# A change to a kernel

A Trainium2 kernel in raw Bass. Each change is traced through the code before it is run; then its result is given, and at the end why.

## The inputs

From the reference program:

~~~python
D_MODEL = 1024
BATCH = 1
SEQ = 4096
DEPTH = 1
DEC_BATCH = 8
DEC_SEQ = 8
PAST_LEN = 1024
PAGE_SIZE = 128
HEAD_DIM = 64
ROT_DIM = HEAD_DIM // 4
ROPE_THETA = 500000.0
EPS = 1e-6
A_HEADS = 6
A_KV_HEADS = 2
DILATED_PATTERNS = ((128, 1), (512, 4), (2048, 16))
WIN_MAX = max(w for w, _ in DILATED_PATTERNS)
B_HEADS = 6
B_KV_HEADS = 2
IDX_HEADS = 8
IDX_DIM = 64
TOPK_MAX = 256
Q_BLOCK = 128
C_HEADS = 4
MEM_LEN = 256
A_Q = A_HEADS * HEAD_DIM
A_KV = A_KV_HEADS * HEAD_DIM
B_Q = B_HEADS * HEAD_DIM
B_KV = B_KV_HEADS * HEAD_DIM
C_Q = C_HEADS * HEAD_DIM
MIX_WIDTH = A_Q + B_Q + C_Q
SPLIT_SIZES = (A_Q, A_KV, A_KV, A_Q, B_Q, B_KV, B_KV, IDX_HEADS * IDX_DIM, IDX_DIM, IDX_HEADS, B_Q, C_Q, C_Q)
SPLIT_POINTS = tuple(int(v) for v in np.cumsum(SPLIT_SIZES)[:-1])
IN_WIDTH = sum(SPLIT_SIZES)
kernel_name = 'hymba_dilated_dsa_memory_step'
_drawn_inputs = setup_inputs
def setup_inputs(seed: int = 0) -> dict:
    key = jax.random.key(seed)
    ks = jax.random.split(key, 20)
    f32 = jnp.float32
    n_pages = PAST_LEN // PAGE_SIZE
    n_phys = (DEC_BATCH * n_pages * 5) // 4
    lw = min(WIN_MAX, PAST_LEN)
    nrm = lambda k, shape, scale=1.0: jax.random.normal(k, shape, f32) * scale
    page_table = jax.random.permutation(ks[10], n_phys)[: DEC_BATCH * n_pages].reshape(DEC_BATCH, n_pages).astype(jnp.int32)
    return {
        'x_prompt': nrm(ks[0], (BATCH, SEQ, D_MODEL)),
        'x_sample': nrm(ks[1], (DEC_BATCH, DEC_SEQ, D_MODEL)),
        'mem_prompt': nrm(ks[2], (BATCH, MEM_LEN, D_MODEL)),
        'cache_win_k': nrm(ks[3], (DEPTH, DEC_BATCH, lw, A_KV_HEADS, HEAD_DIM)),
        'cache_win_v': nrm(ks[4], (DEPTH, DEC_BATCH, lw, A_KV_HEADS, HEAD_DIM)),
        'cache_dsa_k': nrm(ks[5], (DEPTH, n_phys, PAGE_SIZE, B_KV_HEADS, HEAD_DIM)),
        'cache_dsa_v': nrm(ks[6], (DEPTH, n_phys, PAGE_SIZE, B_KV_HEADS, HEAD_DIM)),
        'cache_idx_k': nrm(ks[7], (DEPTH, n_phys, PAGE_SIZE, IDX_DIM)),
        'cache_mem_k': nrm(ks[8], (DEPTH, DEC_BATCH, MEM_LEN, C_HEADS, HEAD_DIM)),
        'cache_mem_v': nrm(ks[9], (DEPTH, DEC_BATCH, MEM_LEN, C_HEADS, HEAD_DIM)),
        'page_table': page_table,
        'g_in': 1.0 + nrm(ks[11], (DEPTH, D_MODEL), 0.01),
        'w_in': nrm(ks[12], (DEPTH, D_MODEL, IN_WIDTH), D_MODEL ** -0.5),
        'w_out': nrm(ks[13], (DEPTH, MIX_WIDTH, D_MODEL), MIX_WIDTH ** -0.5),
        'g_mem': 1.0 + nrm(ks[14], (DEPTH, D_MODEL), 0.01),
        'w_mem_kv': nrm(ks[15], (DEPTH, D_MODEL, 2 * C_Q), D_MODEL ** -0.5),
        'g_final': 1.0 + nrm(ks[16], (D_MODEL,), 0.01),
    }
def setup_inputs(seed=0):
    import zlib
    import numpy as np
    out = dict(_drawn_inputs(seed))
    spreads = {}
    factors = {'g_in': 5.516, 'g_mem': 5.765, 'g_final': 5.715}
    for name, (base, spread) in spreads.items():
        noise = np.random.default_rng([zlib.crc32(name.encode()), seed]).standard_normal(out[name].shape)
        drawn = base * np.exp(spread * noise) if base else spread * noise
        out[name] = __import__('jax').numpy.asarray(drawn.astype(out[name].dtype))
    for name, factor in factors.items():
        out[name] = (out[name] * factor).astype(out[name].dtype)
    return out
~~~

## The kernel

This version passes the check below. Parts that the changes do not touch are left out, as marked.

~~~python
from contextlib import ExitStack
import numpy as np
import concourse.bass as bass
from concourse import mybir
F32 = mybir.dt.float32
BF16 = mybir.dt.bfloat16
U16 = mybir.dt.uint16
I32 = mybir.dt.int32
ALU = mybir.AluOpType
ACT = mybir.ActivationFunctionType
AX = mybir.AxisListType
P = 128
D = 1024
SEQ = 4096
NT = SEQ // P
NSEQ = 8
TDEC = 8
NDEC = NSEQ * TDEC
PAST = 1024
# ... lines 20 to 22 left out
MEM = 256
# ... lines 24 to 28 left out
NEG = -1.0e30
# ... lines 30 to 34 left out
T_IQ, T_AQ, T_BQ, T_CQ, T_AK, T_BK, T_IK, T_N = 0, 4, 7, 10, 12, 13, 14, 15
TW = T_N * P
ROT = 16
WINDOW = 2048
PATTERNS = ((128, 1), (512, 4), (2048, 16))
def project_memory(nc, ins, outs, scr):
    with ExitStack() as ctx:
        def sb(name, shape, dt=F32):
            return ctx.enter_context(nc.sbuf_tensor("m_" + name, shape, dt))
# ... lines 44 to 63 left out
        def _(sp):
# ... lines 65 to 78 left out
        def _(act):
# ... lines 80 to 89 left out
        def _(dve):
# ... lines 91 to 105 left out
        def _(pe):
# ... lines 107 to 123 left out
def project_tokens(nc, ins, outs, scr):
    NLAST = NT // 2
    with ExitStack() as ctx:
        def sb(name, shape, dt=F32):
            return ctx.enter_context(nc.sbuf_tensor("t_" + name, shape, dt))
        def sem(name):
            return ctx.enter_context(nc.semaphore("t_" + name))
# ... lines 131 to 148 left out
        const_in, w_in_s = sem("const_in"), sem("w_in")
# ... lines 150 to 159 left out
        def heads(p, a, n, b=None):
# ... lines 161 to 165 left out
        def _(sp):
            def load(u, p, t, sample=False):
                src = ins["x_sample"] if sample else ins["x_prompt"][bass.ts(t, P), :]
                rows = NDEC if sample else P
                sp.dma_start(x[0:rows, p, :], src).then_inc(x_in[p], 16)
            def store(u, p, t, sample=False):
                rows = NDEC if sample else P
                sp.wait_ge(roped, 2 * u + p + 1)
                at = bass.ts(t, P)
# ... lines 175 to 190 left out
            def step(u, p, t, ahead):
# ... lines 192 to 218 left out
        def _(act):
# ... lines 220 to 251 left out
            def step(u, p, start=False, prev=None, ahead=None):
# ... lines 253 to 273 left out
        def _(dve):
# ... lines 275 to 287 left out
            def rotate(u, p, t):
                dve.wait_ge(z_out, NZ * (2 * u + p + 1))
                dve.wait_ge(const_in, 48)
                dve.tensor_copy(cs[:, p, :], rope[:, bass.ds(t, 1), :]).then_inc(cs_done, 1)
                dve.wait_ge(cs_done, 2 * u + p + 1)
                for pair, part in ((True, 0), (False, 16)):
# ... lines 294 to 307 left out
                    last = dve.tensor_tensor(cut(tb, 8, 16), cut(v, 0, 8), trig(24, 32), ALU.mult)
                    last.then_inc(rope_step, 1)
# ... lines 310 to 323 left out
            def gates(u, p):
# ... lines 325 to 329 left out
                for s, (a, n) in zip((0, 384, 768), ((AG, 384), (BG, 384), (CG, 256))):
                    last = dve.tensor_tensor(z[:, p, a:a + n], z[:, p, a:a + n], sig[:, s:s + n], ALU.mult)
                last.then_inc(gated, 1)
            def step(prev=None, prev_t=None, ahead=None, start=False, x_start=False):
# ... lines 334 to 344 left out
            dve.wait_ge(const_in, 48)
# ... lines 346 to 362 left out
        def _(pe):
# ... lines 364 to 384 left out
            def tile(u, p, prev=None, ahead=None, start=False, prev_start=False):
                pe.wait_ge(xT_ready, 2 * (2 * u + p) + 2)
                for c, (a, n) in enumerate(ZCHUNKS):
                    if c == 2 and prev:
                        turn_z(*prev, start=prev_start)
                    if c == 5 and ahead:
                        turn_x(*ahead)
                    if not (start and c < 2):
                        pe.wait_ge(z_out, NZ * (2 * u + p) + c - 1)
                    for k in range(KD):
                        mm = pe.matmul(zp[(NZ * p + c) % 2][:, 0:n], xT[:, p, k, :], w[:, k, a:a + n],
                                       start=(k == 0), stop=(k == KD - 1))
                    mm.then_inc(z_ready, 1)
            pe.wait_ge(const_in, 48)
# ... lines 399 to 407 left out
class Tally:
    def __init__(self, sem, credit, per, tiles):
        self.sem, self.credit, self.per = sem, credit, per
        self.base = [credit + sum(p * n for p, n in zip(per[:g], tiles[:g])) for g in range(len(per))]
    def at(self, g, j, k):
        if isinstance(j, int):
            return self.base[g] + j * self.per[g] + k
        return j * self.per[g] + (self.base[g] + k)
class Attend:
    def __init__(self, kind, head, chunks):
        self.kind, self.head, self.chunks = kind, head, chunks
        if kind == "C":
            self.slot, self.half, self.out = T_CQ + head // 2, head % 2, (12 + head) * HD
        else:
            self.slot, self.half = (T_AQ if kind == "A" else T_BQ) + head % 3, head // 3
            self.out = (head if kind == "A" else 6 + head) * HD
# ... lines 424 to 456 stand in the diff
        def sb(name, shape, dt=F32):
            return ctx.enter_context(nc.sbuf_tensor(f"{tag}_{name}", shape, dt))
        def tally(name, credit, per):
            return Tally(ctx.enter_context(nc.semaphore(f"{tag}_{name}")), credit, [per(g) for g in groups], tiles)
        io["open"](ctx, sb)
        ident, q_sb = io["ident"], io["q"]
        S = sb("S", [R, 2, SW])
        PT = sb("PT", [P, 2, 4, ptw])
        o_sb = sb("o", [R, D])
# ... lines 466 to 470 left out
        zero_bias = sb("zero_bias", [R, MEM])
        if topk:
            X = sb("X", [R, W])
            relu = sb("relu", [R, 4, 512])
            Y = sb("Y", [R, W])
# ... lines 476 to 482 stand in the diff
            ranks = sb("ranks", [R, 8])
            top8 = sb("top8", [R, 8])
            pick = sb("pick", [R, 8])
        SC = [ctx.enter_context(nc.psum_tensor(f"{tag}_SC{i}", [P, 512], F32)) for i in range(4)]
        TP = [ctx.enter_context(nc.psum_tensor(f"{tag}_TP{i}", [P, 4, R], F32)) for i in range(2)]
        OP = [ctx.enter_context(nc.psum_tensor(f"{tag}_OP{i}", [P, 512], F32)) for i in range(2)]
        n_heads = lambda g: len(g.heads)
        n_att = lambda g: g.n_att
        s_ready = tally("s_ready", 1, lambda g: g.s_all)
        relu_ready = tally("relu_ready", 1, lambda g: g.n_idx)
        idx_added = tally("idx_added", 4, lambda g: g.n_idx)
        s_biased = tally("s_biased", 1, n_att)
        max_ready = tally("max_ready", 1, n_heads)
        exp_done = tally("exp_done", 1, n_heads)
        p_turned = tally("p_turned", 1, n_att)
        pT_ready = tally("pT_ready", 2, n_att)
# ... lines 499 to 524 stand in the diff
            else:
                with eng.Fori(0, groups[g].tiles) as j:
                    body(g, j)
# ... lines 528 to 534 stand in the diff
                pool.memset(PT[:, :, :, :], 0.0).then_inc(set_up, 1)
            else:
                pool.sem_inc(set_up, 1)
        @block.sync
        def _(sp):
            if topk:
                sp.dma_start(pow2[:, :], io["pow2"][0:R, :]).then_inc(const_in, 16)
                sp.dma_start(ranks[:, :], io["ranks"][0:R, :]).then_inc(const_in, 16)
            else:
                sp.sem_inc(const_in, 32)
            io["sync"](sp, sems, o_sb)
        @block.tensor
        def _(pe):
            def bank_free(g, j, n):
                G = groups[g]
                m = n - 4
                if m < 0:
                    wait(pe, s_biased, g, j, 0)
                elif m < G.n_idx:
                    wait(pe, relu_ready, g, j, m + 1)
                else:
                    wait(pe, s_biased, g, j, m - G.n_idx + 1)
            def scores(kind, slot, half, c0, w, bank):
                for n in range(nseq):
                    mm = pe.matmul(bank[0:R, 0:w], io["query"](kind, slot, half, n), io["key"](kind, slot, half, n, c0, w),
                                   start=(n == 0), stop=(n == nseq - 1))
                mm.then_inc(s_ready.sem, 1)
# ... lines 562 to 570 stand in the diff
                    bank_free(g, j, n)
                    scores(A.kind, A.slot, A.half, c0, w, SC[n % 4])
            def values(g, j, a, i):
                G = groups[g]
                A = G.heads[a]
                n = G.first[a] + i
                c0, w = A.chunks[i]
                if i == 0:
                    wait(pe, o_out, g, j, a - 1)
                wait(pe, pT_ready, g, j, n + 1)
# ... lines 581 to 588 left out
            def head_values(g, j, a):
                G = groups[g]
                A = G.heads[a]
                wait(pe, exp_done, g, j, a + 1)
                for i, (c0, w) in enumerate(A.chunks):
                    n = G.first[a] + i
                    wait(pe, pT_ready, g, j, n - 1)
# ... lines 596 to 600 left out
                    if i:
                        values(g, j, a, i - 1)
                values(g, j, a, len(A.chunks) - 1)
            def tile(g, j):
# ... lines 605 to 616 stand in the diff
                    head_values(g, j, a)
# ... lines 618 to 625 stand in the diff
            def head(g, j, a):
                G = groups[g]
                A = G.heads[a]
                n_cols = sum(w for _, w in A.chunks)
                wait(act, max_ready, g, j, a + 1)
                act.activation(S[:, a % 2, 0:n_cols], S[:, a % 2, 0:n_cols], ACT.Exp, bias=negm[:, a % 2:a % 2 + 1],
                               accum_out=lsum[:, a % 2:a % 2 + 1]).then_inc(exp_done.sem, 1)
                for i, (c0, w) in enumerate(A.chunks):
                    n = G.first[a] + i
                    wait(act, pv_done, g, j, n - 1)
                    wait(act, p_turned, g, j, n + 1)
                    nb = w // P
                    if nseq == 1:
                        src, dst = TP[n % 2][:, 0:nb, :], PT[:, n % 2, 0:nb, :]
                    else:
                        src = TP[n % 2][:, 0:nb, :].rearrange("p b (n t) -> p b n t", n=nseq)
                        dst = PT[:, n % 2, 0:nb, :].rearrange("p b (n x) -> p b n x", n=nseq)[:, :, :, 0:R // nseq]
# ... lines 643 to 649 stand in the diff
                act.activation(o_sb[:, A.out:A.out + HD], OP[a % 2][0:R, 0:HD], ACT.Copy,
# ... lines 651 to 658 stand in the diff
                for a in range(len(G.heads)):
# ... lines 660 to 666 stand in the diff
        def _(dve):
            def c(i):
                return col[:, i:i + 1]
            RMIN, RMAX, RANGE, MID, MARGIN, CNT, STEP, HI, LO, KTH, RK, FEW, MANY, T1, CUT, C2, REST, FLOOR, BIG = range(19)
            def head(g, j, a):
# ... lines 672 to 678 stand in the diff
                    if i == 0:
                        wait(dve, p_turned, g, j, G.first[a - 1] if a >= 2 else 0)
                    wait(dve, s_ready, g, j, G.n_idx + n + 1)
                    dve.sem_inc(passed, 1)
                    bias = {"A": io["biasA"], "B": biasB if topk else None, "C": zero_bias}[A.kind]
                    dve.tensor_tensor_reduce(S[:, a % 2, c0 - base:c0 - base + w], SC[(G.n_idx + n) % 4][0:R, 0:w],
                                             bias[:, c0 - base:c0 - base + w], SCALE, FAR, ALU.add, ALU.max,
                                             mc[:, a % 2, i:i + 1]).then_inc(s_biased.sem, 1)
                wait(dve, s_biased, g, j, G.first[a + 1])
# ... lines 688 to 690 left out
            def inverse(g, j, a):
                wait(dve, exp_done, g, j, a + 1)
                if a >= 2:
                    wait(dve, o_out, g, j, a - 1)
                else:
                    wait(dve, o_out, g, j, 0)
# ... lines 697 to 703 stand in the diff
                    ins.then_inc(step.sem, 1)
# ... lines 705 to 721 stand in the diff
                    wait(dve, causal_in, g, j, 16)
                    link(dve.tensor_tensor(X[:, L - lastw:L], X[:, L - lastw:L], io["causal"], ALU.add))
                    link(dve.tensor_reduce(c(RMAX), X[:, 0:L], AX.X, ALU.max))
                    link(dve.tensor_tensor(c(RANGE), c(RMAX), c(RMIN), ALU.subtract))
# ... lines 726 to 730 left out
                def rounds(k0, k1):
                    for k in range(k0, k1):
                        link(dve.tensor_scalar(GE[:, 0:L], X[:, 0:L], c(MID), None, ALU.is_ge, ALU.add,
                                               accum_out=c(CNT)))
# ... lines 735 to 747 stand in the diff
                    dve.tensor_scalar(c(MANY), c(RK), 8.0, None, ALU.is_gt)
                    link(dve.tensor_scalar(pick[:, :], ranks[:, :], c(RK), None, ALU.is_equal))
                    link(dve.tensor_tensor_reduce(pick[:, :], pick[:, :], top8[:, :], 1.0, 0.0, ALU.mult, ALU.add,
                                                  c(KTH)))
# ... lines 752 to 761 stand in the diff
                    link(dve.tensor_scalar(biasB[:, 0:L], biasB[:, 0:L], 1.0, -NEG, ALU.subtract, ALU.mult))
                    link(dve.tensor_tensor(biasB[:, L - lastw:L], biasB[:, L - lastw:L], io["causal"], ALU.add))
                    assert lk[0] == LINKS, lk
# ... lines 765 to 790 stand in the diff
        for name, shape in (("akT", [P, SEQ]), ("bkT", [P, SEQ]), ("ikT", [P, SEQ]), ("av", [P, NT, P]),
                            ("bv", [P, NT, P]), ("ckT", [P, 2, MEM]), ("cv", [P, 2, MEM]), ("ident", [P, P]),
                            ("q", [P, 12, P]), ("iw", [P, 8]), ("biasA", [P, 5 * 512]), ("causal", [P, 512])):
            t[name] = sb(name, shape)
        io.update(ident=t["ident"], q=t["q"], biasA=t["biasA"], causal=t["causal"][:, :], iw=t["iw"])
# ... lines 796 to 804 left out
    def sync(sp, sems, o_sb):
        qkT = scr["qkT"]
        def load(which, g, j):
            rows = bass.ts(TG * g + j, P)
            if which == "q":
                sp.dma_start(t["q"][:, T_IQ:T_AQ, :], qkT[rows, T_IQ * P:T_AQ * P].rearrange("p (s c) -> p s c", c=P))\
                    .then_inc(sems["q_in"].sem, 16)
            elif which == "iw":
                sp.dma_start(t["iw"][:, :], scr["iw"][rows, :]).then_inc(sems["iw_in"].sem, 16)
            elif which == "b":
                sp.dma_start(t["q"][:, T_BQ:T_CQ, :], qkT[rows, T_BQ * P:T_CQ * P].rearrange("p (s c) -> p s c", c=P))\
                    .then_inc(sems["b_in"].sem, 16)
            elif which == "a":
                sp.dma_start(t["q"][:, T_AQ:T_BQ, :], qkT[rows, T_AQ * P:T_BQ * P].rearrange("p (s c) -> p s c", c=P))\
                    .then_inc(sems["ac_in"].sem, 16)
            elif which == "c":
                sp.dma_start(t["q"][:, T_CQ:T_AK, :], qkT[rows, T_CQ * P:T_AK * P].rearrange("p (s c) -> p s c", c=P))\
                    .then_inc(sems["ac_in"].sem, 16)
            elif which == "bias":
                n = 512 * min(g + 1, 5)
                off = S0 - (512 * min(g, 4) + j * P)
                sp.dma_start(t["biasA"][:, 0:n], ins["window"][:, bass.ds(off, n)]).then_inc(sems["bias_in"].sem, 16)
            elif which == "causal":
# ... lines 828 to 852 stand in the diff
                          ("cv", outs["mem_v"].rearrange("(t p) c -> p t c", p=P))):
            dst = t[name][:, :] if name == "ident" else t[name][:, :, :]
            sp.dma_start(dst, src).then_inc(sems["const_in"], 16)
        for g in range(NG):
            rows = slice(512 * g, 512 * (g + 1))
            for name, src, c in (("ikT", qkT, T_IK * P), ("akT", qkT, T_AK * P), ("av", scr["akv"], P),
                                 ("bkT", qkT, T_BK * P), ("bv", outs["dsa_v"], 0)):
                view = src[rows, c:c + P].rearrange("(t p) c -> p t c", p=P)
                dst = (t[name][:, 4 * g:4 * g + 4, :] if name in ("av", "bv") else
# ... lines 862 to 877 stand in the diff
          "causal_width": 512}
    attend(nc, "p", P, 1, groups, io)
def attend_sampled(nc, ins, outs, scr, tag, kinds):
# ... lines 881 to 887 stand in the diff
            return ctx.enter_context(nc.sbuf_tensor(f"{tag}k_{name}", shape, dt))
        def sem(name):
            return ctx.enter_context(nc.semaphore(f"{tag}k_{name}"))
        kT = sb("kT", [P, NSEQ, KEYS])
# ... lines 892 to 897 left out
        iw = sb("iw", [R, 8])
        causal = sb("causal", [R, P])
        biasA = sb("biasA", [R, KEYS])
        io = {"open": lambda c, s: None, "ident": ident, "q": q, "biasA": biasA, "causal": causal[:, :], "iw": iw,
# ... lines 902 to 913 left out
        with ExitStack() as inner:
# ... lines 915 to 919 left out
            passed, cleared, once_in, table_in, loaded, turned, kT_ready, masked = (
                sem(n) for n in ("passed", "cleared", "once_in", "table_in", "loaded", "turned", "kT_ready", "masked"))
            block = inner.enter_context(nc.Block())
            @block.gpsimd
            def _(pool):
                pool.memset(qm[:, :, :], 0.0).then_inc(cleared, 1)
                pool.memset(v[:, :, NB - 1, :], 0.0).then_inc(cleared, 1)
                pool.memset(kT[:, :, PAST:KEYS], 0.0).then_inc(cleared, 1)
                pool.memset(kT2[:, :, PAST:KEYS] if paged else v2[:, 0:1, 0, 0:1], 0.0).then_inc(cleared, 1)
            @block.sync
            def _(sp):
# ... lines 931 to 945 left out
                def sequence(n, start):
                    if not start:
                        sp.wait_ge(turned, NBANK * n)
                        sp.sem_inc(passed, 1)
# ... lines 950 to 979 left out
            def _(pe):
# ... lines 981 to 994 left out
                pe.wait_ge(once_in, 16 * (4 + paged))
# ... lines 996 to 999 left out
            def _(dve):
                dve.wait_ge(once_in, 16 * (4 + paged))
# ... lines 1002 to 1004 left out
                with dve.Fori(0, NSEQ) as n:
                    for b in range(NBANK):
                        dve.wait_ge(turned, NBANK * n + b + 1)
                        to, c = (kT, b * 512) if b < 2 else (kT2, (b - 2) * 512)
# ... lines 1009 to 1024 stand in the diff
def project_out(nc, ins, outs, scr):
    NLAST = NT // 2
    with ExitStack() as ctx:
        def sb(name, shape, dt=F32):
            return ctx.enter_context(nc.sbuf_tensor("f_" + name, shape, dt))
        def sem(name):
            return ctx.enter_context(nc.semaphore("f_" + name))
# ... lines 1032 to 1039 left out
        const_in = sem("const_in")
# ... lines 1041 to 1054 left out
        def _(sp):
            def load(u, p, start):
                last = isinstance(u, int) and u == NLAST
                if not start:
                    sp.wait_ge(h_ready, 4 * u + 2 * p - 2)
                rows = bass.ts(2 * u + p, P)
                if last:
                    sp.dma_start(x[0:NDEC, p, :], ins["x_sample"]).then_inc(t_in[p], 16)
                    sp.dma_start(o[0:NDEC, p, :], scr["o"][SEQ:SEQ + NDEC, :]).then_inc(t_in[p], 16)
                    sp.dma_start(gate[0:NDEC, p, :], scr["gate"][SEQ:SEQ + NDEC, :]).then_inc(t_in[p], 16)
                else:
                    sp.dma_start(x[:, p, :], ins["x_prompt"][rows, :]).then_inc(t_in[p], 16)
                    sp.dma_start(o[:, p, :], scr["o"][rows, :]).then_inc(t_in[p], 16)
                    sp.dma_start(gate[:, p, :], scr["gate"][rows, :]).then_inc(t_in[p], 16)
            sp.dma_start(ident[:, :], ins["ident"]).then_inc(const_in, 16)
            load(0, 0, True)
            load(0, 1, True)
            for k in range(KD):
                sp.dma_start(w[:, k, :], ins["w_out"][k * P:(k + 1) * P, :]).then_inc(const_in, 16)
            sp.dma_start(gf[:, :], ins["g_final"].to_broadcast([P, D])).then_inc(const_in, 16)
# ... lines 1075 to 1079 left out
        def _(pool):
            def store(u, p, start):
                last = isinstance(u, int) and u == NLAST
# ... lines 1083 to 1085 left out
                else:
                    pool.dma_start(outs["y_p"][bass.ts(2 * u + p, P), :], y[:, p, :]).then_inc(stored[p], 16)
# ... lines 1088 to 1091 left out
        def _(dve):
# ... lines 1093 to 1114 left out
            dve.wait_ge(const_in, 16 * (KD + 2))
# ... lines 1116 to 1127 left out
        def _(act):
# ... lines 1129 to 1139 left out
        def _(pe):
# ... lines 1141 to 1172 left out
def shape_tables():
    f = np.float32
    half = ROT // 2
# ... lines 1176 to 1183 left out
    first = WINDOW + 3 * P
    window = weight(np.arange(P)[:, None] - np.arange(first + 512)[None, :] + first)
    u, t = np.arange(PAST + P)[None, :], (np.arange(NDEC) % TDEC)[:, None]
    window_s = np.where(u < PAST + TDEC, weight(PAST + t - u), f(NEG)).astype(f)
    causal = np.where(np.arange(512)[None, :] <= np.arange(512)[:, None], 0.0, NEG).astype(f)
    causal_s = np.where(np.arange(P)[None, :] <= t, 0.0, NEG).astype(f)
# ... lines 1190 to 1209 left out
def kernel(**inputs):
# ... lines 1211 to 1223 left out
    arrays, ins, outs, scr = {}, {}, {}, {}
    given = {name: _np.asarray(inputs[name]).reshape(shape) for name, shape in views.items()}
    given.update(shape_tables())
    for name, a in given.items():
        a = _np.ascontiguousarray(a)
        arrays[f"in_{name}"] = a
        ins[name] = nc.dram_tensor(f"in_{name}", a.shape, _mybir.dt.from_np(a.dtype), kind="ExternalInput").ap()
    for name, shape in _OUTS:
        outs[name] = nc.dram_tensor(f"out_{name}", shape, F32, kind="ExternalOutput").ap()
    for name, shape in SCRATCH.items():
        scr[name] = nc.dram_tensor(f"scr_{name}", shape, F32, kind="Internal").ap()
# ... lines 1235 to 1238 left out
~~~

## The check

Each version is built for the chip and then run in the instruction-level simulator with its race detector on. The run must end, and the outputs must be finite and agree with the reference within bounds. A version can fail by a data race, a semaphore race, a deadlock, NaN or inf, wrong values, a read of memory that it has not written, or a refusal by the build. The simulator fills memory that was never written with NaN and refuses most reads of bytes that still belong to an earlier tile. The race detector takes semaphore waits and drains, with what follows from them, as order. Queue order serves between TensorE's matmuls and transposes, except in the row-tile case below; on another engine it does not order a compute instruction's write after an earlier compute instruction's read, whatever the distance. It also counts as data races, when nothing orders them, two engines on one PSUM bank and 32-partition quadrant, reads included; two matmuls from different row tiles of one tiling mode into one bank and quadrant; and two Pool instructions in which different Q7 cores both read or both write the same 16 partitions, the cores being counted from each operand's start partition. A wait on an engine's compute instruction covers its earlier compute instructions. Most reads of SBUF or PSUM bytes last written under another tensor's name are refused, padding included.

## Change 1, to the kernel above

~~~diff
--- before.py
+++ after.py
@@ -424,33 +424,38 @@
 def spans(lo, hi):
     return [(c, min(512, hi - c)) for c in range(lo, hi, 512)]
 class Group:
-    def __init__(self, tiles, b_chunks, a_chunks, kinds):
-        self.tiles = tiles
-        self.b_chunks = b_chunks if "B" in kinds else []
-        self.width = sum(w for _, w in self.b_chunks)
+    def __init__(self, tiles, idx, b_chunks, a_chunks, kinds):
+        self.tiles, self.idx = tiles, idx
+        self.width = sum(w for _, w in idx)
         order = (0, 3, 1, 4, 2, 5)
         self.heads = []
-        if "A" in kinds:
-            self.heads += [Attend("A", h, a_chunks) for h in order]
-        if "C" in kinds:
-            self.heads += [Attend("C", h, [(0, MEM)]) for h in range(4)]
-        self.first_b = len(self.heads)
         if "B" in kinds:
             self.heads += [Attend("B", h, b_chunks) for h in order]
-        self.n_idx = 8 * len(self.b_chunks)
+        self.n_b = len(self.heads)
+        a_heads = [Attend("A", h, a_chunks) for h in order] if "A" in kinds else []
+        c_heads = [Attend("C", h, [(0, MEM)]) for h in range(4)] if "C" in kinds else []
+        while a_heads or c_heads:
+            self.heads += a_heads[:1] + c_heads[:1]
+            a_heads, c_heads = a_heads[1:], c_heads[1:]
+        self.n_idx = 8 * len(idx)
         self.first = [0]
         for a in self.heads:
             self.first.append(self.first[-1] + len(a.chunks))
         self.n_att = self.first[-1]
-        self.n_a = sum(len(a.chunks) for a in self.heads if a.kind == "A")
         self.s_all = self.n_idx + self.n_att
+        self.n_a = max([self.first[i + 1] for i, a in enumerate(self.heads) if a.kind == "A"], default=0)
+        self.s_b = self.n_idx + self.first[self.n_b]
+    def part(self, a, lo, hi, n):
+        at = lambda k: n * (self.first[k] - self.first[lo]) // (self.first[hi] - self.first[lo])
+        return (at(a), at(a + 1)) if lo <= a < hi else (0, 0)
 ROUNDS = 24
 LINKS = 6 + 3 * ROUNDS + 17
 def attend(nc, tag, R, nseq, groups, io):
     tiles = [g.tiles for g in groups]
     W = max([g.width for g in groups] + [512])
+    WB = max([sum(w for _, w in a.chunks) for g in groups for a in g.heads if a.kind == "B"] + [W])
     SW = max(sum(w for _, w in a.chunks) for g in groups for a in g.heads)
-    topk = any(g.b_chunks for g in groups)
+    topk = any(a.kind == "B" for g in groups for a in g.heads)
     lastw = io["causal_width"]
     ptw = R if nseq == 1 else nseq * (R // nseq * (nseq + 1))
     with ExitStack() as ctx:
@@ -476,7 +481,7 @@
             GE = Y[:, :].bitcast(BF16)[:, 0:W]
             GT = Y[:, :].bitcast(BF16)[:, W:2 * W]
             rank = sb("rank", [R, W], U16)
-            biasB = sb("biasB", [R, W], BF16)
+            biasB = sb("biasB", [R, WB], BF16)
             col = sb("col", [R, 24])
             wtab = sb("wtab", [R, ROUNDS + 1])
             pow2 = sb("pow2", [R, ROUNDS + 1])
@@ -499,26 +504,29 @@
         pv_done = tally("pv_done", 2, n_att)
         inv_ready = tally("inv_ready", 1, n_heads)
         o_out = tally("o_out", 2, n_heads)
-        step = tally("step", 1, lambda g: LINKS if g.b_chunks else 0)
-        q_in = tally("q_in", 16, lambda g: 16)
-        ac_in = tally("ac_in", 16, lambda g: 32)
-        b_in = tally("b_in", 16, lambda g: 16)
-        bias_in = tally("bias_in", 16, lambda g: 16)
-        causal_in = tally("causal_in", 16, lambda g: 16)
-        iw_in = tally("iw_in", 16, lambda g: 16)
-        o_stored = tally("o_stored", 16, lambda g: 16)
+        step = tally("step", 1, lambda g: LINKS if g.idx else 0)
+        q_in = tally("q_in", 16, lambda g: 16 if g.idx else 0)
+        ac_in = tally("ac_in", 16, lambda g: 32 if g.n_att > g.first[g.n_b] else 0)
+        b_in = tally("b_in", 16, lambda g: 16 if g.n_b else 0)
+        bias_in = tally("bias_in", 16, lambda g: 16 if g.n_a else 0)
+        causal_in = tally("causal_in", 16, lambda g: 16 if g.idx else 0)
+        iw_in = tally("iw_in", 16, lambda g: 16 if g.idx else 0)
+        o_stored = tally("o_stored", 16, lambda g: 32 if g.n_att > g.first[g.n_b] else 0)
+        ob_stored = tally("ob_stored", 16, lambda g: 16 if g.n_b else 0)
         const_in = ctx.enter_context(nc.semaphore(f"{tag}_const_in"))
-        keys_in = [ctx.enter_context(nc.semaphore(f"{tag}_keys_in{g}")) for g in range(len(groups))]
+        keys_in = [ctx.enter_context(nc.semaphore(f"{tag}_keys_in{g}")) for g in range(len(groups) // 2 + 1)]
         set_up = ctx.enter_context(nc.semaphore(f"{tag}_set_up"))
         passed = ctx.enter_context(nc.semaphore(f"{tag}_passed"))
         sp_passed = ctx.enter_context(nc.semaphore(f"{tag}_sp_passed"))
         copied = ctx.enter_context(nc.semaphore(f"{tag}_copied"))
         sems = dict(s_ready=s_ready, s_biased=s_biased, idx_added=idx_added, step=step, q_in=q_in, ac_in=ac_in,
-                    b_in=b_in, bias_in=bias_in, causal_in=causal_in, iw_in=iw_in, o_stored=o_stored, o_out=o_out,
+                    b_in=b_in, bias_in=bias_in, causal_in=causal_in, iw_in=iw_in, o_stored=o_stored, ob_stored=ob_stored, o_out=o_out,
                     const_in=const_in, keys_in=keys_in, copied=copied, sp_passed=sp_passed)
         block = ctx.enter_context(nc.Block())
         def wait(eng, t, g, j, k):
             eng.wait_ge(t.sem, t.at(g, j, k))
+        def index_items(G):
+            return [(2 * h2 + half, c0, w) for h2 in range(4) for c0, w in G.idx for half in range(2)]
         def over_tiles(eng, g, body):
             if groups[g].tiles == 1:
                 body(g, 0)
@@ -528,7 +536,7 @@
         @block.gpsimd
         def _(pool):
             for t in (s_ready, relu_ready, idx_added, s_biased, max_ready, exp_done, p_turned, pT_ready, pv_done,
-                      inv_ready, o_out, step, q_in, ac_in, b_in, bias_in, causal_in, iw_in, o_stored):
+                      inv_ready, o_out, step, q_in, ac_in, b_in, bias_in, causal_in, iw_in, o_stored, ob_stored):
                 pool.sem_inc(t.sem, t.credit)
             pool.memset(zero_bias[:, :], 0.0).then_inc(set_up, 1)
             if nseq > 1:
@@ -562,9 +570,9 @@
             def head_scores(g, j, a):
                 G = groups[g]
                 A = G.heads[a]
-                if a == 0:
+                if a == G.n_b:
                     wait(pe, ac_in, g, j, 32)
-                if a == G.first_b:
+                if a == 0 and G.n_b:
                     wait(pe, b_in, g, j, 16)
                 for i, (c0, w) in enumerate(A.chunks):
                     n = G.n_idx + G.first[a] + i
@@ -605,12 +613,11 @@
                 G = groups[g]
                 if G.n_idx:
                     wait(pe, q_in, g, j, 16)
-                    for h in range(8):
-                        for i, (c0, w) in enumerate(G.b_chunks):
-                            n = h * len(G.b_chunks) + i
-                            bank_free(g, j, n)
-                            scores("I", T_IQ + h // 2, h % 2, c0, w, SC[n % 4])
-                head_scores(g, j, 0)
+                    for n, (h, c0, w) in enumerate(index_items(G)):
+                        bank_free(g, j, n)
+                        scores("I", T_IQ + h // 2, h % 2, c0, w, SC[n % 4])
+                if G.heads:
+                    head_scores(g, j, 0)
                 for a in range(len(G.heads)):
                     if a + 1 < len(G.heads):
                         head_scores(g, j, a + 1)
@@ -618,8 +625,8 @@
             pe.wait_ge(const_in, io["n_const"])
             pe.wait_ge(set_up, io["n_set_up"])
             for g in range(len(groups)):
-                if io["n_keys"]:
-                    pe.wait_ge(keys_in[g], io["n_keys"])
+                if io["n_keys"] and g % 2 == 0 and g < len(groups) - 1:
+                    pe.wait_ge(keys_in[g // 2], io["n_keys"])
                 over_tiles(pe, g, tile)
         @block.scalar
         def _(act):
@@ -643,7 +650,9 @@
                     act.activation(dst, src, ACT.Copy).then_inc(pT_ready.sem, 1)
             def out(g, j, a):
                 A = groups[g].heads[a]
-                if a == 0:
+                if a == 0 and groups[g].n_b:
+                    wait(act, ob_stored, g, j, 0)
+                if a == groups[g].n_b:
                     wait(act, o_stored, g, j, 0)
                 wait(act, pv_done, g, j, groups[g].first[a + 1])
                 wait(act, inv_ready, g, j, a + 1)
@@ -651,8 +660,7 @@
                                scale=linv[:, a % 2:a % 2 + 1]).then_inc(o_out.sem, 1)
             def tile(g, j):
                 G = groups[g]
-                for n in range(G.n_idx):
-                    w = G.b_chunks[n % len(G.b_chunks)][1]
+                for n, (h, c0, w) in enumerate(index_items(G)):
                     wait(act, idx_added, g, j, n - 3)
                     wait(act, s_ready, g, j, n + 1)
                     act.activation(relu[:, n % 4, 0:w], SC[n % 4][0:R, 0:w], ACT.Relu).then_inc(relu_ready.sem, 1)
@@ -660,7 +668,8 @@
                     head(g, j, a)
                     if a:
                         out(g, j, a - 1)
-                out(g, j, len(G.heads) - 1)
+                if G.heads:
+                    out(g, j, len(G.heads) - 1)
             for g in range(len(groups)):
                 over_tiles(act, g, tile)
         @block.vector
@@ -672,7 +681,7 @@
                 G = groups[g]
                 A = G.heads[a]
                 base = A.chunks[0][0]
-                if a == 0:
+                if a == G.n_b:
                     wait(dve, bias_in, g, j, 16)
                 for i, (c0, w) in enumerate(A.chunks):
                     n = G.first[a] + i
@@ -697,7 +706,7 @@
                 dve.reciprocal(linv[:, a % 2:a % 2 + 1], lsum[:, a % 2:a % 2 + 1]).then_inc(inv_ready.sem, 1)
             def tile(g, j):
                 G = groups[g]
-                nb, L = len(G.b_chunks), G.width
+                nb, L = len(G.idx), G.width
                 lk = [0]
                 def link(ins):
                     lk[0] += 1
@@ -705,17 +714,17 @@
                     wait(dve, step, g, j, lk[0])
                 def index_scores():
                     wait(dve, iw_in, g, j, 16)
-                    for n in range(G.n_idx):
-                        h = n // nb
-                        c0, w = G.b_chunks[n % nb]
+                    last = {}
+                    for n, (h, c0, w) in enumerate(index_items(G)):
                         x, r = X[:, c0:c0 + w], relu[:, n % 4, 0:w]
                         wait(dve, relu_ready, g, j, n + 1)
-                        if h == 0:
+                        if c0 not in last:
                             dve.tensor_scalar(x, r, io["iw"][:, 0:1], None, ALU.mult).then_inc(idx_added.sem, 1)
                         else:
-                            wait(dve, idx_added, g, j, n - nb + 1)
+                            wait(dve, idx_added, g, j, last[c0] + 1)
                             dve.scalar_tensor_tensor(x, r, io["iw"][:, h:h + 1], x, ALU.mult, ALU.add)\
                                 .then_inc(idx_added.sem, 1)
+                        last[c0] = n
                     wait(dve, idx_added, g, j, G.n_idx)
                 def bracket():
                     link(dve.tensor_reduce(c(RMIN), X[:, 0:L], AX.X, ALU.min))
@@ -735,13 +744,14 @@
                         link(dve.tensor_scalar(c(STEP), c(CNT), float(TOPK), 0.5, ALU.is_ge, ALU.subtract))
                         link(dve.scalar_tensor_tensor(c(MID), c(STEP), wtab[:, k + 1:k + 2], c(MID),
                                                       ALU.mult, ALU.add))
-                def select():
+                def find_value():
                     dve.tensor_tensor(c(HI), c(MID), c(MARGIN), ALU.add)
                     link(dve.tensor_tensor(c(LO), c(MID), c(MARGIN), ALU.subtract))
                     link(dve.tensor_scalar(Y[:, 0:L], X[:, 0:L], c(HI), FAR, ALU.is_gt, ALU.mult))
                     link(dve.tensor_tensor(Y[:, 0:L], Y[:, 0:L], X[:, 0:L], ALU.add))
                     dve.sem_inc(passed, 1)
                     link(dve.max(top8[:, :], Y[:, 0:L]))
+                def find_rank():
                     link(dve.tensor_scalar(GT[:, 0:L], X[:, 0:L], c(HI), None, ALU.is_gt, ALU.add, accum_out=c(CNT)))
                     link(dve.tensor_scalar(c(RK), c(CNT), -1.0, float(TOPK), ALU.mult, ALU.add))
                     dve.tensor_scalar(c(FEW), c(RK), 8.0, None, ALU.is_le)
@@ -752,10 +762,12 @@
                     link(dve.tensor_tensor(c(KTH), c(KTH), c(FEW), ALU.mult))
                     dve.scalar_tensor_tensor(c(CUT), c(HI), c(MANY), c(KTH), ALU.mult, ALU.add)
                     link(dve.scalar_tensor_tensor(c(FLOOR), c(LO), c(MANY), c(KTH), ALU.mult, ALU.add))
+                def rank_equals():
                     dve.tensor_scalar(GT[:, 0:L], X[:, 0:L], c(CUT), None, ALU.is_gt, ALU.add, accum_out=c(C2))
                     link(dve.tensor_scalar(GE[:, 0:L], X[:, 0:L], c(FLOOR), None, ALU.is_ge))
                     link(dve.tensor_scalar(c(REST), c(C2), -1.0, float(TOPK), ALU.mult, ALU.add))
                     link(dve.tensor_tensor_scan(rank[:, 0:L], GE[:, 0:L], GT[:, 0:L], 0.0, ALU.add, ALU.subtract))
+                def make_bias():
                     link(dve.scalar_tensor_tensor(biasB[:, 0:L], rank[:, 0:L], c(REST), GT[:, 0:L],
                                                   ALU.is_le, ALU.max))
                     link(dve.tensor_tensor(biasB[:, 0:L], biasB[:, 0:L], GE[:, 0:L], ALU.mult))
@@ -765,26 +777,36 @@
                 if nb:
                     index_scores()
                     bracket()
-                n = G.first_b
-                for a in range(len(G.heads)):
-                    if nb and a == n:
-                        if n == 0:
-                            rounds(0, ROUNDS)
-                        select()
+                n_heads = len(G.heads)
+                tail = 0 if n_heads == 0 else max(G.n_b, n_heads - 4)
+                ends = (find_value, find_rank, rank_equals, make_bias)
+                for a in range(n_heads):
                     head(g, j, a)
                     if a:
                         inverse(g, j, a - 1)
-                    if nb and a < n:
-                        rounds(ROUNDS * a // n, ROUNDS * (a + 1) // n)
-                inverse(g, j, len(G.heads) - 1)
+                    if nb and a < tail:
+                        rounds(*G.part(a, 0, tail, ROUNDS))
+                    elif nb:
+                        ends[a - tail]()
+                if n_heads:
+                    inverse(g, j, n_heads - 1)
+                elif nb:
+                    rounds(0, ROUNDS)
+                    for end in ends:
+                        end()
             dve.wait_ge(const_in, io["n_const"])
             dve.wait_ge(set_up, 2)
             for g in range(len(groups)):
                 over_tiles(dve, g, tile)
 def attend_prompt(nc, ins, outs, scr):
     NG, TG = NT // 4, 4
-    groups = [Group(TG, spans(0, 512 * (g + 1)), spans(512 * max(0, g - 4), 512 * (g + 1)), "ABC")
-              for g in range(NG)]
+    upto = lambda g: spans(0, 512 * (g + 1))
+    window = lambda g: spans(512 * max(0, g - 4), 512 * (g + 1))
+    groups = []
+    for g in range(NG):
+        groups.append(Group(1, upto(g), upto(g - 1), window(g), "ABC" if g else "AC"))
+        groups.append(Group(TG - 1, upto(g), upto(g), window(g), "ABC"))
+    groups.append(Group(1, [], upto(NG - 1), [], "B"))
     t = {}
     S0 = WINDOW + 3 * P
     def opened(ctx, sb):
@@ -828,25 +850,36 @@
                 sp.dma_start(t["causal"][:, :], ins["causal"][bass.ts(j, P), :]).then_inc(sems["causal_in"].sem, 16)
         def wait(name, g, j, k):
             sp.wait_ge(sems[name].sem, sems[name].at(g, j, k))
-        def tile(g, j, nxt):
-            G = groups[g]
+        def tile(s, j, four, jt, nxt):
+            G = groups[s]
             if nxt:
-                wait("s_ready", g, j, G.n_idx)
+                wait("s_ready", s, j, G.n_idx)
                 load("q", *nxt)
-                wait("idx_added", g, j, G.n_idx)
+                wait("idx_added", s, j, G.n_idx)
                 load("iw", *nxt)
-                wait("s_ready", g, j, G.n_idx + G.first[G.first_b])
+            if G.idx:
+                if G.n_b:
+                    wait("s_ready", s, j, G.s_b)
+                load("b", four, jt)
+            if G.n_b:
+                wait("o_out", s, j, G.n_b)
+                sp.dma_start(scr["o"][bass.ts(TG * four + jt - 1, P), 384:768], o_sb[:, 384:768])\
+                    .then_inc(sems["ob_stored"].sem, 16)
+            if nxt:
+                wait("s_biased", s, j, G.n_a)
+                sp.sem_inc(sems["sp_passed"], 1)
+                load("bias", *nxt)
+                wait("s_ready", s, j, G.s_all)
                 load("a", *nxt)
                 load("c", *nxt)
-                wait("s_biased", g, j, G.n_a)
-                sp.sem_inc(sems["sp_passed"], 1)
-                load("bias", *nxt)
-                wait("step", g, j, LINKS)
+            if G.idx:
+                wait("o_out", s, j, len(G.heads))
+                for a, b in ((0, 384), (768, 1024)):
+                    sp.dma_start(scr["o"][bass.ts(TG * four + jt, P), a:b], o_sb[:, a:b])\
+                        .then_inc(sems["o_stored"].sem, 16)
+            if nxt:
+                wait("step", s, j, LINKS)
                 load("causal", *nxt)
-                wait("s_ready", g, j, G.s_all)
-                load("b", *nxt)
-            wait("o_out", g, j, len(G.heads))
-            sp.dma_start(scr["o"][bass.ts(TG * g + j, P), :], o_sb[:, :]).then_inc(sems["o_stored"].sem, 16)
         for which in ("q", "iw"):
             load(which, 0, 0)
         for name, src in (("ident", ins["ident"]), ("ckT", scr["mem_kT"].rearrange("p (h n) -> p h n", h=2)),
@@ -862,16 +895,19 @@
                        t[name][:, rows].rearrange("p (t c) -> p t c", c=P))
                 sp.dma_start(dst, view).then_inc(sems["keys_in"][g], 16)
             if g == 0:
-                for which in ("a", "c", "bias", "causal", "b"):
+                for which in ("a", "c", "bias", "causal"):
                     load(which, 0, 0)
         for i, name in enumerate(("win_k", "win_v")):
             sp.dma_start(outs[name], scr["akv"][SEQ - 2048:SEQ, i * P:(i + 1) * P]).then_inc(sems["copied"], 16)
         for g in range(NG):
-            with sp.Fori(0, TG - 1) as j:
-                tile(g, j, (g, j + 1))
-            tile(g, TG - 1, (g + 1, 0) if g + 1 < NG else None)
+            tile(2 * g, 0, g, 0, (g, 1))
+            with sp.Fori(0, TG - 2) as j:
+                tile(2 * g + 1, j, g, j + 1, (g, j + 2))
+            tile(2 * g + 1, TG - 2, g, TG - 1, (g + 1, 0) if g + 1 < NG else None)
+        tile(2 * NG, 0, NG, 0, None)
         sp.wait_ge(sems["copied"], 32)
-        sp.wait_ge(sems["o_stored"].sem, 16 + 16 * NT)
+        sp.wait_ge(sems["o_stored"].sem, 16 + 32 * NT)
+        sp.wait_ge(sems["ob_stored"].sem, 16 + 16 * NT)
     io = {"open": opened, "query": lambda kind, slot, half, n: t["q"][HD * half:HD * half + HD, slot, :],
           "key": key, "value": value, "sync": sync, "ident": None, "q": None,
           "pow2": ins["pow2"], "ranks": ins["ranks"], "n_const": 32 + 48, "n_set_up": 2, "n_keys": 80,
@@ -881,7 +917,8 @@
     R, KEYS = NDEC, PAST + P
     NB = KEYS // P
     paged = kinds == "B"
-    groups = [Group(1, spans(0, KEYS), spans(0, KEYS), kinds)]
+    keys = spans(0, KEYS)
+    groups = [Group(1, keys, [], [], ""), Group(1, [], keys, [], "B")] if paged else [Group(1, [], [], keys, kinds)]
     DIAG = NSEQ * (R // NSEQ * (NSEQ + 1))
     with ExitStack() as ctx:
         def sb(name, shape, dt=F32):
@@ -1009,16 +1046,19 @@
                         dve.tensor_copy(to[:, bass.ds(n, 1), c:c + 512].rearrange("p n c -> p (n c)"), tr[b][:, :])\
                             .then_inc(kT_ready, 1)
         def sync(sp, sems, o_sb):
-            for name, amount in (("q_in", 16), ("ac_in", 32), ("b_in", 16)):
-                sp.sem_inc(sems[name].sem, amount)
-            sp.dma_start(iw[:, :], scr["iw"][SEQ:SEQ + R, :]).then_inc(sems["iw_in"].sem, 16)
-            sp.dma_start(causal[:, :], ins["causal_s"]).then_inc(sems["causal_in"].sem, 16)
-            sp.dma_start(biasA[:, :], ins["window_s"]).then_inc(sems["bias_in"].sem, 16)
-            sp.wait_ge(sems["o_out"].sem, sems["o_out"].at(0, 0, len(groups[0].heads)))
+            for name in ("q_in", "b_in") if paged else ("ac_in",):
+                sp.sem_inc(sems[name].sem, 32)
+            if paged:
+                sp.dma_start(iw[:, :], scr["iw"][SEQ:SEQ + R, :]).then_inc(sems["iw_in"].sem, 16)
+                sp.dma_start(causal[:, :], ins["causal_s"]).then_inc(sems["causal_in"].sem, 16)
+            else:
+                sp.dma_start(biasA[:, :], ins["window_s"]).then_inc(sems["bias_in"].sem, 16)
+            last = len(groups) - 1
+            sp.wait_ge(sems["o_out"].sem, sems["o_out"].at(last, 0, len(groups[last].heads)))
             for a, b in (((384, 768),) if paged else ((0, 384), (768, 1024))):
                 sp.dma_start(scr["o"][SEQ:SEQ + R, a:b], o_sb[:, a:b]).then_inc(sems["copied"], 16)
             sp.wait_ge(sems["copied"], 16 if paged else 32)
-            for name in ("iw_in", "causal_in", "bias_in"):
+            for name in ("iw_in", "causal_in") if paged else ("bias_in",):
                 sp.wait_ge(sems[name].sem, 32)
         io.update(key=key, value=value, sync=sync)
         attend(nc, tag, R, NSEQ, groups, io)
~~~

### Trace

1. Inventory of the diff, in order.
- `Group`: separate `idx` and `b_chunks`; B heads first, then A and C interleaved; new `n_b`, `s_b`, `part`; `n_a` redefined.
- `attend`: `WB`, `topk`, and `biasB` sized `[R, WB]`.
- Tallies made conditional; `o_stored` is 32 per tile; new `ob_stored`; `keys_in` has `len(groups) // 2 + 1` entries; new `index_items`.
- Pool credits `ob_stored`.
- PE: moved waits on `ac_in` and `b_in`, new index order over `SC[n % 4]`, `keys_in` only for even g.
- ACT: `ob_stored`/`o_stored` waits, relu order, guard for no heads.
- DVE: `bias_in` at `a == G.n_b`, `last` in `index_scores`, selection split into four parts at the tail heads.
- Prompt: 17 groups, B of a tile run in the next tile; SP `tile` rewritten; final waits.
- Sampled: paged becomes two groups, one with index only and one with B only; SP increments changed.

2. Head counts. Prompt group 0 has "AC": 6+4 = 10 heads, `n_b` 0. Groups 1 to 15 have 16 heads, `n_b` 6. Group 16 has 6. All are even, so the `a % 2` slots of `S` and `OP` keep their parity across tiles, and the credits of 2 in `o_out` still mean "two heads ago".

3. `biasB`: which tile's bias does a B head read? Group 2g has B chunks `upto(g - 1)`, 512·g wide, and the tile before (group 2g-1) ran `make_bias` with L = 512·g. Widths match. The write in tile t comes at a = 15, after B heads 0 to 5 on DVE; the write follows the linked steps, and `wait(dve, step, g, j, lk[0])` waits on a later DVE instruction, which covers the earlier reads. The next tile's reads come after the last link's wait. Ordered.

4. Do the rounds sum to 24? With 16 heads, `tail` = max(6, 12) = 12 and `part(a, 0, 12, 24)` goes from 0 to 24. With 10 heads `tail` = 6, also 0 to 24. Then a - tail is 0..3, the four `ends`. The links are the same ones, regrouped, so `assert lk[0] == LINKS` keeps its count.

5. Index order. For g = 0 there is one chunk: items are h = 0,1,...,7, 8 items. For three chunks the items are (0,c0),(1,c0),(0,c1),(1,c1)... The first visit of each c0 is h = 0, which uses `iw[:, 0:1]` and writes X; h = 1 waits for `last[c0] + 1`. `n_idx` is a multiple of 8, so `relu[:, n % 4]` parity holds.

6. Prompt SP: first tile (0,0): `s_ready` 8, load q and iw for (0,1), load b for row 0, `s_biased` to `n_a`, bias, `s_all`, a and c, o stores, `step`, causal. Group 1 tile 0: PE waits `b_in` at 16+16, met by the load. `ob_stored` stores to row 0, and at group 2 (four 1, jt 0) to row 3; the last tile stores row 31. Could SP block ahead of what it feeds? Each wait is on the current tile, whose inputs were loaded in the previous one. No cycle shows. ACT's first B `out` waits `ob_stored`, and head `n_b` waits `o_stored`; final counts are 16+32·32 and 16+16·32. Those agree.

7. `keys_in`: PE waits at g = 0,2,...,14 on entries 0..7; SP loads eight. The ninth entry is unused.

8. Prompt group 16 has `n_idx` 0. Its first `bank_free` has m = -4 and waits `s_biased` at (16, 0, 0), all attention chunks of the earlier tiles. Those came through PE after the index scores, and in the previous tile the first four of them each needed one of the last four relus to free its bank; the last user of each bank is covered. Fine there, because the previous tile has heads.

9. Does the same hold in the sampled paged call? `groups = [Group(1, keys, [], [], ""), Group(1, [], keys, [], "B")]`. KEYS = 1152, spans of 512, 512, 128, so group 0 has `n_idx` = 24 and no heads: `n_att` 0. PE writes items 20, 21, 22, 23 into SC[0], SC[1], SC[2], SC[3]; item 20 waited only for `relu_ready` of item 16, item 23 for that of item 19.

10. PE then enters group 1. `if G.n_idx` is skipped, and `head_scores(1, 0, 0)` waits `b_in`: at(1,0,16) = 16 + 0 + 16 = 32; Pool's credit 16 and SP's `sem_inc` of 32 meet it early. Then chunk 0, n = 0: `bank_free` has m = -4 and does `wait(pe, s_biased, g, j, 0)`. The base for group 1 is 1 + 0·1 = 1, which is the Pool credit alone. The next chunks, n = 1 and 2, do likewise, into SC[1] and SC[2].

11. Is there another wait that would order them after ACT's `act.activation(relu[:, n % 4, 0:w], SC[n % 4][0:R, 0:w], ACT.Relu)` of items 20, 21, 22? `scores` holds matmuls and an increment only. The `keys_in` wait needs g even, and g = 1. ACT's relu n waits `s_ready` n + 1 and `idx_added` n - 3, so ACT may lag behind PE. `relu_ready` values 21 to 23 are never awaited by PE before these writes. Earlier, group 0's index scores and the score chunks of a head lay in one tile, where the branch `elif m < G.n_idx` waited on the relu; the split removes that branch for B.

12. So PE's matmul into SC[0] and ACT's read of SC[0] for item 20 touch the same bank, quadrants and bytes with no order. The Trainium skill's PSUM page makes different engines on one bank and quadrant a collision, with no arbitration by the chip. The detector counts it as a data race whatever the timing. The overwritten scores could also give wrong index values, but that is the later symptom.

13. Remaining places. The sampled increments: `q_in` 48 ≥ 32; `ac_in` 48 = 16+32; `iw_in`, `causal_in` or `bias_in` reach 32. DVE group 0 runs rounds and all ends, group 1 reads `biasB` after. `WB` equals 1152 for paged and 4096 for the prompt, so no growth there.

14. Weighing: the prompt pipeline closes in the printed lines; the paged sampled call leaves three banks unguarded on every schedule. The forecast is a data race between TensorE writes and ScalarE reads of SC.

Verdict before the run: it fails with a data race (chance of passing: 5 in 100).

### Result

The version failed with a data race.

~~~text
PsumBankConflict: PSUM bank conflict (core 0): PE WRITE(b_SC0) and the earlier Activation READ(b_SC0) both use PSUM bank 0, partitions 0-31, and nothing orders them: the earlier instruction is Activation instruction #4442 and engine PE is only synchronized with Activation instructions through #4441.
Prior Instruction I-38776 : ACT Activation wait:S[b_s_ready]>=22 out=[dt.float32@b_relu_set:[[2048, 64], [1, 512]]] in=[dt.float32@b_SC0_set:[[512, 64], [1, 512]], 0, 1, 0] func=ActivationFunctionType.Relu  update:S[b_relu_ready]++1
Current Instruction I-38017 :  PE Matmult wait:S[b_s_biased]>=1 out=[dt.float32@b_SC0_set:[[512, 64], [1, 512]]] in=[dt.float32@bk_kT_set:[[9216, 64], [1, 512]], dt.float32@bk_qm_set+4032:[[6912, 64], [1, 64]]] start_tensor_calc=True stop_tensor_calc=False tile_size=(64, 64) tile_position=(0, 0) 
~~~

## Trying a fix

Steps 9 to 12 found it: PE writes `b_SC0` after `s_biased` >= 1, the bare credit, while ACT's relu of item 21, waiting `b_s_ready` >= 22, may still read it. `bank_free` must also await the last relus in a tile without index items.

~~~diff
--- before.py
+++ after.py
@@ -559,4 +559,6 @@
                 if m < 0:
                     wait(pe, s_biased, g, j, 0)
+                    if not G.n_idx:
+                        wait(pe, relu_ready, g, j, 0)
                 elif m < G.n_idx:
                     wait(pe, relu_ready, g, j, m + 1)
~~~

In the paged call the base of `relu_ready` for group 1 is 1 + 24 = 25, so PE writes no bank until all 24 relus have completed. They need nothing from group 1, so no cycle arises. Prompt group 16 gets the same wait, already met through its index sums. Neither group adds relu increments, so no later one can race. The risk left is a second fault in the reordered prompt loads or the sampled increments. Chance of passing: 80 in 100.

The patched version stopped with an error in the simulator.

~~~text
RuntimeError: Attempt to wait on semaphore #111 f_y_ready but uncleared and last updated by m_kT_ready
~~~

### A second try, on top of the first

The bank conflict is gone, and a fault that it hid shows. In the last phase a wait meets semaphore #111, now `f_y_ready`, which still holds what `m_kT_ready` of the first phase left. No phase between updated #111, so numbers likely go round and are taken again once used up. Change 1 takes more: `keys_in` grows from 8 to 17 // 2 + 1 = 9 for the prompt and from 1 to 2 for the paged call, and `ob_stored` adds one in each of three `attend` calls, five in all. A repair can return each call to its former number. `keys_in` needs entries 0 to 7 only, and one otherwise. `sp_passed` is only incremented in the printed lines and can be `passed`, likewise never awaited there, which pays for `ob_stored`.

~~~diff
--- before.py
+++ after.py
@@ -515,8 +515,8 @@
         ob_stored = tally("ob_stored", 16, lambda g: 16 if g.n_b else 0)
         const_in = ctx.enter_context(nc.semaphore(f"{tag}_const_in"))
-        keys_in = [ctx.enter_context(nc.semaphore(f"{tag}_keys_in{g}")) for g in range(len(groups) // 2 + 1)]
+        keys_in = [ctx.enter_context(nc.semaphore(f"{tag}_keys_in{g}")) for g in range(max(1, len(groups) // 2))]
         set_up = ctx.enter_context(nc.semaphore(f"{tag}_set_up"))
         passed = ctx.enter_context(nc.semaphore(f"{tag}_passed"))
-        sp_passed = ctx.enter_context(nc.semaphore(f"{tag}_sp_passed"))
+        sp_passed = passed
         copied = ctx.enter_context(nc.semaphore(f"{tag}_copied"))
         sems = dict(s_ready=s_ready, s_biased=s_biased, idx_added=idx_added, step=step, q_in=q_in, ac_in=ac_in,
~~~

Each `attend` call takes as many semaphores as before change 1: 8, 1 and 1 for `keys_in`, and one more for `ob_stored` against one fewer for `sp_passed`. `f_y_ready` should then get a clear number again. The risks are that a left-out line waits on `passed`, that increments by SP and DVE on one semaphore are refused, and that numbers are handed out by another rule. The simulator had already reached the last phase, so earlier faults are unlikely. Chance of passing: 82 in 100.

The patched version passed the check.

The run confirms both patches together, with no run on a chip. They cure the faults and give up the overlap of PE's first B scores with ACT's last relus; group 16's wait adds no needed order. "its index sums" is false of group 16, which has none: those of group 15 meet its wait. "relu of item 21" is item 20: `n + 1` plus the credit gives 22. "one otherwise" is false: the sampled `sync` fills no `keys_in` entry; the spare keeps the count. That nothing awaits `passed` rests on left-out lines. The second patch clears no semaphore: it restores the counts, so further added semaphores can bring the fault back.

## Why change 1 failed

The rule, from the check, is that two engines on one bank and quadrant need an order. In the earlier one-group form `elif m < G.n_idx` gave it, since index items and B scores shared a tile.

The Trainium skill's PSUM page says the chip does not arbitrate such a meeting: it raises an error and readers mostly get wrong data. A run on a chip can therefore end in that error with wrong values, and the scores can be overwritten before the relu reads them (not run).

The second fault's rule comes from the simulator's message: a semaphore that takes over a number still holding an earlier one's count may not be waited on before it is cleared. The former counts of semaphores kept the last phase clear of that.

The trace in hindsight. The forecast was right for the first run. Steps 9 to 12 decided it.

Step 14, "leaves three banks unguarded", is false: `head_scores(g, j, a + 1)` runs before `head_values`, so n = 3 (head 1, m = -1) also writes SC[3] with only the `s_biased` wait, making four banks, against items 20 to 23.

Step 11, "`relu_ready` values 21 to 23 are never awaited", is false for semaphore values: 21 is awaited by item 23, and the unawaited ones are 22 to 25.

The first try brought out a second fault, which the trace did not forecast. Steps 1 and 7 note the new `ob_stored` and the unused ninth `keys_in` entry, but no step counts what they take from the supply of semaphores. That the prompt groups and counts close, as steps 2 to 8 argued, agrees with the patched version, whose added wait asks nothing new of a prompt group with index items.

To carry over. When a change splits one loop body into two groups that share PSUM banks, evaluate each "first trips" wait of the second group when the first group contributes nothing to the counter it waits on, and check that the last readers of every bank are still awaited. Count the semaphores that a change adds as well, unused ones included.
